# A change to a kernel

A Trainium2 kernel in raw Bass. Each change is traced through the code before it is run; then its result is given, and at the end why.

## The inputs

From the reference program:

~~~python
D_MODEL = 1024
BATCH = 1
SEQ = 512
DEPTH = 1
GRID_W = 64
Q_BLOCK = 128
ROPE_THETA = 10000.0
EPS = 1e-6
H_A = 8
QK_NOPE = 64
QK_ROPE = 32
V_DIM_A = 64
Q_LORA = 256
KV_LORA = 128
H_B = 8
KV_B = 2
HD_B = 64
D_FF = 4 * D_MODEL
PLE_DIM = 256
IN_SPLITS = [Q_LORA, KV_LORA + QK_ROPE, H_B * HD_B, KV_B * HD_B, KV_B * HD_B, D_MODEL, D_MODEL]
D_IN = sum(IN_SPLITS)
DEPTH_2 = 2
N_A_LAYERS = DEPTH_2 // 2
N_B_LAYERS = DEPTH_2 - N_A_LAYERS
GDN_HEADS = 8
GDN_DK = 128
GDN_DV = 128
GDN_QK_WIDTH = GDN_HEADS * GDN_DK
GDN_V_WIDTH = GDN_HEADS * GDN_DV
GDN_CONV = 4
GDN_CHUNK = 64
GDN_IN_WIDTH = 2 * GDN_QK_WIDTH + 2 * GDN_V_WIDTH + 2 * GDN_HEADS
FOX_HEADS = 16
FOX_HD = 64
FOX_WIDTH = FOX_HEADS * FOX_HD
FOX_QBLOCK = 128
KV_WIDTH = 2 * FOX_WIDTH + FOX_HEADS
D_FF_2 = int(math.ceil(8 * D_MODEL / 3 / 256) * 256)
RMS_EPS = 1e-6
_drawn_inputs = setup_inputs
def setup_inputs(seed=0):
    out = dict(first_inputs(seed))
    for name, value in second_inputs(seed + 1).items():
        if name != "x":
            out[name + "_2"] = value
    return out
def setup_inputs(seed=0):
    import zlib
    import numpy as np
    out = dict(_drawn_inputs(seed))
    spreads = {}
    factors = {'g_mix': 4.895, 'g_qa': 8.0, 'g_kva': 5.612, 'g_qn': 8.0, 'g_kn': 8.0, 'g_ple': 25.83}
    for name, (base, spread) in spreads.items():
        noise = np.random.default_rng([zlib.crc32(name.encode()), seed]).standard_normal(out[name].shape)
        drawn = base * np.exp(spread * noise) if base else spread * noise
        out[name] = __import__('jax').numpy.asarray(drawn.astype(out[name].dtype))
    for name, factor in factors.items():
        out[name] = (out[name] * factor).astype(out[name].dtype)
    return out
~~~

## The kernel

This version passes the check below. Parts that the changes do not touch are left out, as marked.

~~~python
import math
import numpy as np
P = 128
T = 512
TT = T // P
D = 1024
DT = D // P
EPS = 1e-6
GRID_W = 64
ROPE_THETA = 10000.0
HEADS = 8
NOPE, ROPE, DV_A = 64, 32, 64
# ... lines 13 to 42 left out
N_CONV = CONV_TAPS * 3 * GH
CONST_AT = {}
_col = 0
for _name, _n in [("identity", P), ("heads_of_pair", 2), ("ones", 1), ("causal_bias", P),
# ... lines 47 to 51 left out
def shape_constants():
    c = np.zeros((P, N_CONST), np.float32)
    def put(name, value):
        at, n = CONST_AT[name]
        c[:, at:at + n] = value
    row, col = np.arange(P)[:, None], np.arange(P)[None, :]
    put("identity", row == col)
# ... lines 59 to 81 left out
class Chunk:
    def __init__(self, first, i=0, per_turn=0):
        assert per_turn % 2 == 0
        self.slot = first % 2
        self.number = first + i * per_turn if per_turn else first
        self.uses = first // 2 + 1 + i * (per_turn // 2) if per_turn else first // 2 + 1
        self.first, self.i, self.per_turn = first, i, per_turn
# ... lines 89 to 92 left out
        self.place, self.at = place, at
# ... lines 94 to 117 left out
class Weights:
# ... lines 119 to 160 left out
        at = names.index(name)
# ... lines 162 to 165 left out
    def split_high(self, act, chunk):
        if chunk.first >= self.total:
            return
        width = self.width[chunk.first]
        act.wait_ge(self.loaded[chunk.slot], 16 * chunk.uses)
        if chunk.first in self.apart:
            act.wait_ge(self.products, self.apart[chunk.first][2])
        elif chunk.first >= 2:
            act.wait_ge(self.products, self.tiles_at(chunk, -1))
        self.nc.scalar.copy(self.high_of(chunk.first)[:, 0:width],
                            self.raw[:, chunk.slot, 0:width]).then_inc(self.high_ready, 1)
    def tiles_at(self, chunk, by=0):
        at = self.tiles_before[chunk.first + by]
# ... lines 179 to 192 left out
    def split_low_vector(self, dve, n):
        if n >= self.total:
            return
        width = self.width[n]
        dve.wait_ge(self.high_ready, n + 1)
        self.nc.vector.tensor_tensor(out=self.low_of(n)[:, 0:width],
                                     in0=self.raw[:, n % 2, 0:width],
                                     in1=self.high_of(n)[:, 0:width].bitcast(self.f32),
                                     op=self.sub).then_inc(self.low_ready, 1)
    def split_low_all(self, pool, name):
        first = self.start[name] + 1
        for turns, items in dict(self.plan)[name]:
# ... lines 205 to 220 left out
    def cols(matrix, kt, n, at, tiles=2):
# ... lines 222 to 302 left out
def build_program(nc, w, plan, constants, tables, out):
# ... lines 304 to 311 left out
    def place(name, at, shape, dtype=mybir.dt.float32):
        under = int(at * 256)
        if under == 0:
            with nc.sbuf_tensor(name, shape, dtype) as tensor:
                return tensor
        with nc.sbuf_tensor(name + "_under", [P, under], mybir.dt.float32), nc.sbuf_tensor(name, shape, dtype) as tensor:
            return tensor
    def stage(label, at=None):
        return Stage(nc, label, place, at)
    with ctx:
        weights = Weights(nc, enter, plan, w["weights"])
        const = enter(nc.sbuf_tensor("const", [P, N_SMALL_CONST], f32))
        gains = enter(nc.sbuf_tensor("gains", [P, N_GAINS], f32))
        conv = enter(nc.sbuf_tensor("conv", [P, N_CONV], f32))
        x = enter(nc.sbuf_tensor("x_stream", [P, DT, T], f32))
        square_sum = enter(nc.sbuf_tensor("square_sum", [P, T], f32))
        psum = enter(nc.psum_tensor("psum", [P, 8, T], f32))
# ... lines 329 to 331 left out
        identity, ones = constant("identity"), constant("ones")
# ... lines 333 to 335 left out
        def product(bank, w_parts, a_parts, first, last):
            (wh, wl), (ah, al) = w_parts, a_parts
            nc.tensor.matmul(bank, wh, ah, start=first, stop=False)
            nc.tensor.matmul(bank, wh, al, start=False, stop=False)
            return nc.tensor.matmul(bank, wl, ah, start=False, stop=last)
        def product_by_parts(pe, k, banks, w_parts, x_parts, high_done, low_done):
            (wh, wl), (xh, xl) = w_parts, x_parts
            columns = [(bank, slice(m * P, (m + 1) * P)) for m, bank in enumerate(banks)]
            pe.wait_ge(high_done, k + 1)
            for bank, sl in columns:
                nc.tensor.matmul(psum[:, bank, :], wh[:, k, sl], xh, start=k == 0, stop=False)
                nc.tensor.matmul(psum[:, bank, :], wl[:, k, sl], xh, start=False, stop=False)
            pe.wait_ge(low_done, k + 1)
            for bank, sl in columns:
                last = nc.tensor.matmul(psum[:, bank, :], wh[:, k, sl], xl, start=False, stop=k == DT - 1)
# ... lines 351 to 358 left out
        def front(gates, split, q_a, k_a, v_a, qk_b, v_b):
# ... lines 360 to 379 left out
            with stage("front", 152) as s:
                entry = NextEntry(s, "mixer", lambda t: gain("g_mix", t), split, factor, 6, 7, squares)
                latent_stat, head_stat = s.sbuf("latent_stat", [P, 3, 2 * TT], f32), s.sbuf("head_stat", [P, 3, 6 * TT * 2], f32)
# ... lines 383 to 399 left out
                with nc.Block() as block:
                    @block.sync
                    def _(sp):
# ... lines 403 to 409 left out
                        sp.dma_start(conv[:], w["conv"]).then_inc(conv_in, 16)
# ... lines 411 to 414 left out
                    def _(pe):
# ... lines 416 to 429 left out
                                    last = nc.tensor.matmul(psum[:, 6, at:at + 1], source[:, j * P:(j + 1) * P], ones, start=True, stop=True)
                            last.then_inc(latent_summed, 1)
                        def latent_spreads():
                            pe.wait_ge(latent_inverted, 1)
# ... lines 434 to 441 stand in the diff
                            for j in range(TT):
                                at = 16 + (n * TT + j) * 2
                                last = nc.tensor.matmul(psum[:, 6, at:at + 2], squares[:, n % 2, j * P:(j + 1) * P],
                                                        constant("heads_of_pair"), start=True, stop=True)
                            last.then_inc(head_summed, 1)
                        def spread_heads(n):
# ... lines 448 to 452 left out
                            for j in range(TT):
                                at = (n * TT + j) * 2
                                for half in range(2):
                                    last = nc.tensor.matmul(psum[half * HD_B:(half + 1) * HD_B, 6 + n % 2, j * P:(j + 1) * P],
                                                            head_stat[:, 2, at + half:at + half + 1].broadcast_to([P, HD_B]),
                                                            identity, start=True, stop=True)
# ... lines 459 to 467 left out
                        whole_tile(c0 + 1, 0, 2, split)
# ... lines 469 to 475 left out
                        for m in range(4, 9):
                            if m % 2 == 0:
                                chunk_ready(c0 + m // 2)
                            whole_tile(c0 + m // 2, m % 2, free(m), split)
# ... lines 480 to 485 left out
                        whole_tile(c0 + 4, 1, free(9), split)
# ... lines 487 to 491 left out
                        for n in range(Q_TILES):
                            bank = free(first_q + n)
                            for k in range(2):
                                last = product(psum[:, bank, :], [y[:, k, n * P:(n + 1) * P] for y in parts],
# ... lines 496 to 498 left out
                        for j in range(TT):
                            last = nc.tensor.transpose(psum[:, 7, j * P:(j + 1) * P], values[:, j * P:(j + 1) * P], identity)
# ... lines 501 to 513 left out
                        for g in range(n_gates):
                            if g % 2 == 0:
                                chunk_ready(gate_chunk + g // 2)
                            whole_tile(gate_chunk + g // 2, g % 2, free(first_gate + g), split)
# ... lines 518 to 520 left out
                    def _(act):
# ... lines 522 to 539 left out
                        nc.scalar.activation(latent_stat[:, 1, :], latent_stat[:, 0, :], ACT.Sqrt).then_inc(latent_root, 1)
# ... lines 541 to 587 left out
                    def _(dve):
# ... lines 589 to 591 left out
                        def low(c):
                            weights.split_low_vector(dve, c)
# ... lines 594 to 630 left out
                        for tile, size in ((0, Q_LORA), (1, KV_LORA)):
                            at = slice(TT * tile, TT * (tile + 1))
                            nc.vector.tensor_scalar(latent_stat[:, 0, at], psum[:, 6, TT * (1 + tile):TT * (2 + tile)], 1.0 / size, EPS,
                                                    ALU.mult, ALU.add).then_inc(latent_mean, 1)
                        dve.wait_ge(latent_root, 1)
                        nc.vector.reciprocal(latent_stat[:, 2, :], latent_stat[:, 1, :]).then_inc(latent_inverted, 1)
# ... lines 637 to 659 left out
                        for n in range(Q_TILES):
                            bank = (first_q + n) % 4
                            dve.wait_ge(weights.products, first_q + n + 1)
                            if n < n_q:
                                for side, rows in enumerate((lower, upper)):
                                    last = nc.vector.tensor_scalar(q_a[0:NOPE, 2 * n + side, :], psum[rows, bank, :], DQ_A ** -0.5, None,
                                                                   ALU.mult)
                            else:
                                last = nc.vector.tensor_copy(q_rope[:, n - n_q, :], psum[:, bank, :])
# ... lines 669 to 698 left out
        def attention(label, pairs, out_split, forget=False, prob=None, decayed=None, at=None):
# ... lines 700 to 702 left out
            with stage(label, at) as s:
# ... lines 704 to 722 left out
                with nc.Block() as block:
                    @block.tensor
                    def _(pe):
# ... lines 726 to 742 left out
                        def turn(u):
# ... lines 744 to 746 left out
                            for kt in range(blocks(u)):
                                last = nc.tensor.transpose(psum[:, 4 + u % 2, kt * P:(kt + 1) * P],
                                                           prob_tiles[:, u % 6, kt * P:(kt + 1) * P], identity)
# ... lines 750 to 818 left out
                    def _(act):
                        if forget:
                            nc.scalar.copy(identity_16[:], identity).then_inc(bias_ready, 1)
# ... lines 822 to 888 left out
        def whole_tile(chunk, m, bank, split):
            high, low = weights.parts(Chunk(chunk), DT)
            sl = slice(m * P, (m + 1) * P)
            for k in range(DT):
                last = product(psum[:, bank, :], (high[:, k, sl], low[:, k, sl]),
                               (split[:, 0, k, :], split[:, 1, k, :]), k == 0, k == DT - 1)
            last.then_inc(weights.products, 1)
        class NextEntry:
            def __init__(self, s, prefix, gain_at, split, factor, sum_bank, spread_bank, squares=None, root=True):
                self.gain_at, self.split, self.factor, self.squares, self.root_taken = gain_at, split, factor, squares, root
                self.sum_bank, self.spread_bank = sum_bank, spread_bank
# ... lines 900 to 905 left out
            def high(self, act, k):
                nc.scalar.activation(self.split[:, 0, k, :], x[:, k, :], ACT.Copy, scale=self.gain_at(k)).then_inc(self.high_done, 1)
# ... lines 908 to 947 left out
                for j in range(TT):
                    last = nc.tensor.matmul(psum[:, self.sum_bank, j:j + 1], square_sum[:, j * P:(j + 1) * P], ones,
                                            start=True, stop=True)
                last.then_inc(self.summed, 1)
# ... lines 952 to 959 stand in the diff
                nc.scalar.activation(self.stat[:, 1, :], self.stat[:, 0, :], ACT.Sqrt).then_inc(self.rooted, 1)
            def copy_factor(self, act):
                act.wait_ge(self.spread, 1)
                nc.scalar.copy(self.factor[:], psum[:, self.spread_bank, :]).then_inc(self.factor_ready, 1)
# ... lines 964 to 973 left out
        class Merge:
# ... lines 975 to 995 left out
            def scalar(self, act):
                weights.split_high(act, Chunk(self.start + 1))
                for i in range(2):
                    weights.split_high(act, Chunk(self.start + 2 * i + 2))
                    for m in range(4):
                        act.wait_ge(self.summed, 4 * i + m + 1)
                        nc.scalar.activation(self.merged[:, 0, 4 * i + m, :], self.part[:, 0, m, :], ACT.Copy,
                                             scale=0.5).then_inc(self.high_ready, 1)
                    weights.split_high(act, Chunk(self.start + 2 * i + 3))
            def vector(self, dve):
# ... lines 1006 to 1017 left out
                weights.split_low_vector(dve, self.start + 1)
                for i in range(2):
                    for m in range(4):
                        gate(i, 0, m)
                    weights.split_low_vector(dve, self.start + 2 * i + 2)
# ... lines 1023 to 1030 left out
                    weights.split_low_vector(dve, self.start + 2 * i + 3)
        class MixerOut:
# ... lines 1033 to 1037 left out
            def tensor(self, pe):
# ... lines 1039 to 1045 left out
                for t in range(2, DT):
# ... lines 1047 to 1050 left out
                    whole_tile(start + t // 2, t % 2, t % 4, merged)
# ... lines 1052 to 1058 left out
            def vector(self, dve):
# ... lines 1060 to 1062 left out
                for t in range(DT):
# ... lines 1064 to 1069 left out
                    if t % 2:
                        weights.split_low_vector(dve, self.start + t // 2 + 2)
        class Mlp:
# ... lines 1073 to 1085 left out
            def bank_of(self, half, i):
                return self.out_bank[i % 8] if half else i % 6
# ... lines 1088 to 1091 left out
            def tensor(self, pe):
                def up(half, c):
                    pe.wait_ge(weights.low_ready, self.up_chunk(half, c) + 1)
                    for m in range(2):
# ... lines 1096 to 1102 left out
                        whole_tile(self.up_chunk(half, c), m, self.bank_of(half, i), self.entry.split)
# ... lines 1104 to 1134 left out
            def scalar(self, act):
                weights.split_high(act, Chunk(self.start + 2))
                for half in range(2):
                    for i in range(self.half_tiles):
# ... lines 1139 to 1144 left out
                        nc.scalar.activation(self.relu[:, i % 2, :], psum[:, self.bank_of(half, i), :], ACT.Relu).then_inc(self.rectified, 1)
# ... lines 1146 to 1162 left out
            def vector(self, dve):
# ... lines 1164 to 1176 left out
                weights.split_low_vector(dve, self.start + 2)
                for half in range(2):
                    for i in range(self.half_tiles):
# ... lines 1180 to 1189 left out
                        if i % 2 and n > 1:
                            weights.split_low_vector(dve, self.up_chunk(half, i // 2) + 2)
                    if half == 1:
                        self.embedding.low(dve)
                    for c in range(self.half_chunks - 1):
                        weights.split_low_vector(dve, self.down_chunk(half, c) + 2)
                    if half == 0:
# ... lines 1197 to 1200 left out
                        weights.split_low_vector(dve, self.down_chunk(0, self.half_chunks - 1) + 2)
                for m in range(DT + 2):
# ... lines 1203 to 1209 left out
                    if m == 5:
                        weights.split_low_vector(dve, self.embedding.start + 1)
        class Embedding:
# ... lines 1213 to 1236 left out
            def keep(self, act, m):
                act.wait_ge(weights.products, weights.tiles_before[self.start] + m + 1)
                nc.scalar.activation(self.kept[:, m, :], psum[:, Mlp.out_bank[m], :], ACT.Copy, scale=0.5).then_inc(self.read, 1)
        class PleGate:
# ... lines 1241 to 1249 left out
            def tensor(self, pe):
                bank = Mlp.out_bank
# ... lines 1252 to 1254 left out
                for k in range(DT):
                    product_by_parts(pe, k, bank[0:2], (high, low), (self.entry.split[:, 0, k, :], self.entry.split[:, 1, k, :]),
# ... lines 1257 to 1261 left out
                for t in range(2, DT):
# ... lines 1263 to 1266 left out
                    whole_tile(self.start + t // 2, t % 2, bank[t % 4], self.entry.split)
# ... lines 1268 to 1289 left out
            def vector(self, dve):
                weights.split_low_vector(dve, self.start + 1)
# ... lines 1292 to 1294 left out
                for t in range(DT + 2):
# ... lines 1296 to 1301 left out
                    if t == 0:
                        weights.split_low_vector(dve, self.start + 2)
# ... lines 1304 to 1316 left out
                    if t % 2 and 1 < t < DT - 1:
                        weights.split_low_vector(dve, self.start + t // 2 + 2)
        class FinalEntry:
            sum_bank, factor_bank, residual_bank = 6, 7, 6
# ... lines 1321 to 1336 left out
            def first_high(self, act, t):
                if t == 0:
                    act.wait_ge(self.gains_ready, 1)
                nc.scalar.activation(self.first_split[:, 0, t, :], x[:, t, :], ACT.Copy,
# ... lines 1341 to 1391 left out
                nc.vector.reciprocal(inverted, self.stat[:, 4:6, :]).then_inc(self.inverted, 1)
            def roots(self, act):
                act.wait_ge(self.steps, 4)
                nc.scalar.activation(self.stat[:, 4:6, :], self.stat[:, 0:2, :], ACT.Sqrt).then_inc(self.rooted, 1)
# ... lines 1396 to 1408 stand in the diff
                nc.scalar.copy(self.factor, psum[:, self.factor_bank, :]).then_inc(self.factor_ready, 1)
            def copy_residual_factor(self, act):
                act.wait_ge(self.residual_spread, 1)
                nc.scalar.copy(self.residual_factor, psum[:, self.residual_bank, :]).then_inc(self.residual_ready, 1)
# ... lines 1413 to 1430 left out
        class Closing:
# ... lines 1432 to 1445 left out
            def tensor(self, pe):
# ... lines 1447 to 1454 left out
                    last = nc.tensor.matmul(psum[:, self.out_bank[1], j:j + 1], self.squares[:, (DT - 1) % 2, j * P:(j + 1) * P], ones,
                                            start=True, stop=True)
                last.then_inc(self.summed, 1)
# ... lines 1458 to 1465 stand in the diff
            def square(self, act, m):
                act.wait_ge(weights.products, self.last_tiles + m + 1)
                if m >= 3:
# ... lines 1469 to 1471 left out
                if m < 2:
                    nc.scalar.activation(self.saved_tiles[:, m, :], psum[:, self.out_bank[m], :], ACT.Copy,
# ... lines 1474 to 1537 left out
        class TokenClosing:
# ... lines 1539 to 1546 left out
            def turn_x(self, pe, j):
                if j >= 1:
                    pe.wait_ge(self.x_kept, j)
                for m in range(DT):
                    last = nc.tensor.transpose(psum[:, 6 + m // 4, m % 4 * P:(m % 4 + 1) * P], x[:, m, j * P:(j + 1) * P], identity)
# ... lines 1552 to 1612 left out
        class Projection:
# ... lines 1614 to 1618 left out
            def tensor(self, pe):
                start, split, before, out_bank = self.start, self.split, self.before, self.closing.out_bank
                def free(bank):
                    if before is not None:
                        before.wait_bank(pe, bank)
                    return bank
# ... lines 1625 to 1635 left out
                for c in range(1, self.chunks):
                    pe.wait_ge(weights.low_ready, start + c + 1)
                    for m in range(2):
                        whole_tile(start + c, m, free(out_bank[2 * c + m]), split)
# ... lines 1640 to 1651 left out
            def vector(self, dve):
                weights.split_low_vector(dve, self.start + 1)
                for c in range(self.chunks):
# ... lines 1655 to 1657 left out
                    if c + 2 <= self.chunks:
                        weights.split_low_vector(dve, self.start + c + 2)
                    if c + 2 == self.chunks:
                        weights.split_low_vector(dve, self.closing.next_chunk)
                self.closing.vector(dve)
        class GatedFeedForward:
# ... lines 1664 to 1673 left out
            def bank_of(f):
                return 2 * (f % 3)
            def sync(self, sp):
                weights.load_for(sp, self.label)
            def tensor(self, pe):
                start, f_tiles, split, bank_of, hidden = self.start, self.f_tiles, self.entry.split, self.bank_of, self.hidden
# ... lines 1680 to 1682 left out
                whole_tile(start + 2, 0, bank_of(2), split)
                self.entry.spread_factor(pe)
                whole_tile(start + 2, 1, bank_of(2) + 1, split)
                for f in range(3, f_tiles):
                    pe.wait_ge(weights.low_ready, start + f + 1)
                    pe.wait_ge(self.gate_ready, f - 2)
                    whole_tile(start + f, 0, bank_of(f), split)
                    pe.wait_ge(self.inner_ready, f - 2)
                    whole_tile(start + f, 1, bank_of(f) + 1, split)
# ... lines 1692 to 1747 left out
            def vector(self, dve):
                start, f_tiles, entry = self.start, self.f_tiles, self.entry
                weights.split_low_vector(dve, start + 2)
# ... lines 1751 to 1754 left out
                weights.split_low_vector(dve, start + 3)
                dve.wait_ge(entry.factor_ready, 1)
                for f in range(f_tiles):
                    bank = self.bank_of(f)
# ... lines 1759 to 1761 left out
                    nc.vector.tensor_tensor(out=self.gate[:, f % 2, :], in0=psum[:, bank, :], in1=entry.factor[:],
# ... lines 1763 to 1772 left out
                    nc.vector.scalar_tensor_tensor(out=self.inner[:, f % 2, :], in0=self.gated[:, f % 2, :], scalar=0.5,
                                                   in1=psum[:, bank + 1, :], op0=ALU.mult, op1=ALU.mult).then_inc(self.inner_ready, 1)
# ... lines 1775 to 1777 left out
                    if f >= 1:
                        weights.split_low_vector(dve, start + f + 3)
                for c in range(1, self.down_chunks - 1):
                    weights.split_low_vector(dve, start + f_tiles + c + 2)
                if not self.by_tokens:
                    weights.split_low_vector(dve, self.closing.next_chunk)
# ... lines 1784 to 1786 left out
        def copy_to(target, scale=None):
            def finish(bank, tile):
                if scale is None:
                    return nc.vector.tensor_copy(target[:, ds(tile, 1), :], psum[:, bank:bank + 1, :])
                return nc.vector.tensor_scalar(target[:, ds(tile, 1), :], psum[:, bank:bank + 1, :], scale, None, ALU.mult)
            return finish
        def gdn_project(ahead_of, split, qkv, z2, lower, columns, scratch, kept, spare, inverses):
            start = weights.start["gdn_in"]
            order = [GH + i for i in range(GH)] + [i for i in range(GH)] + [2 * GH + i for i in range(GH)]
            n_tiles = len(order)
            z_chunk = start + 1 + n_tiles // 2
            NH = TT * GH
            to_rows, solver_rows, inverse_out, inverse_t_out, inverse_in, rows_out = kept
            inverse, inverse_t = inverses
            def chunk_of(o):
                return start + o // 2 + (1 if o >= 2 else 0)
            def tile_done(o):
# ... lines 1804 to 1810 stand in the diff
                decay = s.sbuf("decay", [P, GH, P], f32)
                grown = s.sbuf("grown", [P, 2, GH, P], f32)
                masks = s.sbuf("masks", [P, 2, P], f32)
                gate_gain = place("gate_gain", 153, [P, P])
# ... lines 1815 to 1823 left out
                (bank_free, tap_done, convolved, tanh_ready, activated, z_read, squared, rows_summed, rows_logged, logs_turned, selector_ready, consts_in, col_dve, col_act, col_pe,
                 rows_written, diff_ready, diff_exp, kk_done, lower_ready, solver_in, made, taken, eye_in, rows_at) = [s.sem(n) for n in (
                    "bank_free", "tap_done", "convolved", "tanh_ready", "activated", "z_read", "squared", "rows_summed", "rows_logged", "logs_turned", "selector_ready", "consts_in",
# ... lines 1827 to 1843 left out
                with nc.Block() as block:
                    @block.sync
                    def _(sp_):
# ... lines 1847 to 1857 left out
                        for n in range(TT):
                            if n >= 2:
                                sp_.wait_ge(diff_ready, n - 1)
                            sp_.dma_start(grown[:, n % 2, :, :].rearrange("p h t -> p (h t)"),
                                          to_rows[0, n * GH:(n + 1) * GH, :].rearrange("(o h) t -> o (h t)", o=1).broadcast_to([P, GH * P])
# ... lines 1863 to 1899 left out
                    def _(pe):
# ... lines 1901 to 1910 left out
                        def turn_logs(side):
                            pe.wait_ge(rows_logged, side + 1)
                            for n in range(TT):
                                last = nc.tensor.transpose(psum[:, log_bank[side], n * P:(n + 1) * P],
                                                           row_logs[:, side, n * P:(n + 1) * P], identity)
# ... lines 1916 to 1943 left out
                        for k in range(DT):
                            product_by_parts(pe, k, (2, 3), (high, low), (split[:, 0, k, :], split[:, 1, k, :]),
                                             entry.high_done, entry.low_done)
# ... lines 1947 to 1954 stand in the diff
                                    last = nc.tensor.transpose(psum[:, 4, j * 2 * GH:(j + 1) * 2 * GH], ba_rows[:, j * P:(j + 1) * P],
                                                               identity[0:2 * GH, 0:2 * GH])
                                last.then_inc(ba_turned, 1)
                            if o == GH + 2:
                                row_sums(0)
                            if o == GH + 4:
# ... lines 1961 to 1963 left out
                                nc.tensor.matmul(psum[:, 4, 3 * NH:4 * NH], ones.broadcast_to([P, P]), g, start=True, stop=True).then_inc(col_pe, 1)
                            if o == GH + 5:
                                pe.wait_ge(col_dve, 8)
                                nc.tensor.transpose(psum[0:NH, 5, P:2 * P], R1, identity).then_inc(col_pe, 1)
# ... lines 1968 to 1973 left out
                        for side in range(2):
                            for half in range(2):
# ... lines 1976 to 1978 left out
                                for j in range(TT):
                                    if half == 0:
                                        if side == 0:
                                            pe.wait_ge(bank_free, n_tiles - 3 + j)
# ... lines 1983 to 1985 left out
                                    for k in range(4):
                                        a = 4 * half + k
                                        token = [split[:, n, a, j * P:(j + 1) * P] for n in range(2)]
                                        last = product(psum[:, gate_banks[side][j], :], token, [p[:, k, :] for p in parts], a == 0, a == DT - 1)
# ... lines 1990 to 1992 left out
                                if side == half == 0:
                                    pe.wait_ge(col_dve, 12)
                                    nc.tensor.transpose(psum[0:NH, 5, 3 * P:4 * P], R2, identity).then_inc(col_pe, 1)
                    @block.scalar
                    def _(act):
# ... lines 1998 to 2010 left out
                        for o in range(n_tiles):
                            tile = order[o]
                            act.wait_ge(weights.products, tile_done(o))
                            if o < 2:
# ... lines 2015 to 2026 stand in the diff
                                i = o - 1 if o <= GH else o - 5
                                act.wait_ge(activated, i + 1)
                                nc.scalar.activation(squares_of(i), qkv[:, order[i], :], ACT.Square).then_inc(squared, 1)
# ... lines 2030 to 2047 left out
                        for side in range(2):
                            weights.split_high(act, Chunk(z_chunk + 2 + 2 * side))
                            for j in range(TT):
                                o = n_tiles + TT * side + j
# ... lines 2052 to 2055 left out
                                nc.scalar.activation(tanh[:, o % 2, :], psum[:, gate_banks[side][j], :], ACT.Tanh, scale=0.5).then_inc(tanh_ready, 1)
# ... lines 2057 to 2072 left out
                    def _(dve):
                        ahead.vector(dve)
                        weights.split_low_vector(dve, start + 1)
                        entry.factors(dve)
                        weights.split_low_vector(dve, start + 2)
                        entry.operand(dve)
                        weights.split_low_vector(dve, start + 3)
# ... lines 2080 to 2102 left out
                        def solve(j):
# ... lines 2104 to 2112 left out
                            nc.vector.tensor_tensor(out=part, in0=M[:, j, j + 1:SOLVE].unsqueeze(2).broadcast_to([P, rest, done]),
                                                    in1=X[:, j, 0:done].unsqueeze(1).broadcast_to([P, rest, done]), op=ALU.mult).then_inc(made, 1)
# ... lines 2115 to 2117 left out
                        def column_step(o):
                            if o == 4:
# ... lines 2120 to 2123 left out
                                nc.vector.tensor_tensor(out=y[:, :, GH:2 * GH], in0=ba[:, :, GH:2 * GH],
                                                        in1=head_row[:, 1, :].unsqueeze(1).broadcast_to([P, TT, GH]), op=ALU.add).then_inc(col_dve, 1)
# ... lines 2126 to 2130 left out
                            if o == GH + 3:
# ... lines 2132 to 2134 left out
                                nc.vector.scalar_tensor_tensor(out=per_chunk(g), in0=sp[:, :, GH:2 * GH], scalar=-1.0,
                                                               in1=head_row[:, 2, :].unsqueeze(1).broadcast_to([P, TT, GH]),
# ... lines 2137 to 2165 left out
                        beside = {n_tiles - 2: (0, 1), n_tiles - 1: (2, 3)}
                        for o in range(n_tiles):
                            tile = order[o]
                            dve.wait_ge(tap_done, o + 1)
                            for tap in (2, 1, 0):
                                back = 3 - tap
                                if tap < 2:
# ... lines 2173 to 2179 stand in the diff
                                entry.residual(dve, o - 2)
                            for step in beside.get(o, ()):
                                solve(step)
# ... lines 2183 to 2191 stand in the diff
                        for step in range(8, 14):
                            solve(step)
                        weights.split_low_vector(dve, z_chunk + 2)
# ... lines 2195 to 2203 left out
                        weights.split_low_vector(dve, z_chunk + 3)
                        for side in range(2):
                            for j in range(TT):
                                o = n_tiles + TT * side + j
                                dve.wait_ge(tanh_ready, o + 1)
                                dve.wait_ge(activated, o - 1)
                                nc.vector.scalar_tensor_tensor(out=mixed[:, o % 2, :].rearrange("p (h c) -> p h c", h=4),
                                                               in0=psum[:, gate_banks[side][j], :].rearrange("p (h c) -> p h c", h=4), scalar=0.5,
                                                               in1=gate_gain[:].unsqueeze(1).broadcast_to([P, 4, P]),
                                                               op0=ALU.mult, op1=ALU.mult).then_inc(z_read, 1)
                                dve.wait_ge(z_read, TT * side + j + 1)
                                nc.vector.scalar_tensor_tensor(out=z2[:, j, side * T:(side + 1) * T], in0=tanh[:, o % 2, :], scalar=1.0,
                                                               in1=mixed[:, o % 2, :], op0=ALU.add, op1=ALU.mult).then_inc(activated, 1)
                            if side == 0:
                                weights.split_low_vector(dve, z_chunk + 4)
        class GdnChain:
            def __init__(self, s, qkv, z2, lower, columns, kept, spare, inverses, split):
# ... lines 2221 to 2243 left out
                def column(c, n, half):
                    at = n * GH + 4 * half
                    return c[:, at:at + 4].unsqueeze(2).broadcast_to([P, 4, P])
                def bank(job):
                    return job_of[job] % 8
                def result(job):
                    return psum[:, bank(job), :].rearrange("p (h c) -> p h c", h=4)
                def wait_job(engine, job):
                    engine.wait_ge(done, job_of[job] + 1)
                def tensor(pe):
# ... lines 2254 to 2259 left out
                    def keys_turned(n):
                        for half in range(2):
                            b = take(("kt", n, half), (kd_ready, 2 * n + half + 1))
                            for i, h in enumerate(half_heads[half]):
                                last = nc.tensor.transpose(psum[:, b, i * P:(i + 1) * P], of(GH, h, n), identity)
                            last.then_inc(done, 1)
                    def values_turned(n):
                        for half in range(2):
                            b = take(("vt", n, half), (bv_ready, 2 * n + half + 1))
                            for i, h in enumerate(half_heads[half]):
                                last = nc.tensor.transpose(psum[:, b, i * P:(i + 1) * P], of(2 * GH, h, n), identity)
# ... lines 2271 to 2361 left out
                    def turn(n):
                        for half in range(2):
                            pe.wait_ge(gated, 2 * n + half + 1)
                            b = take(("turn", n, half), (turn_low, 2 * n + half + 1))
                            for i, h in enumerate(half_heads[half]):
                                last = nc.tensor.transpose(psum[:, b, i * P:(i + 1) * P], z2[:, n, h * P:(h + 1) * P], identity)
# ... lines 2368 to 2399 left out
                def sync(sp):
# ... lines 2401 to 2403 left out
                    for n in range(TT):
# ... lines 2405 to 2408 left out
                        sp.dma_start(grown[:].rearrange("p h t -> p (h t)"),
                                     to_rows[1, n * GH:(n + 1) * GH, :].rearrange("(o h) t -> o (h t)", o=1).broadcast_to([P, GH * P])
# ... lines 2411 to 2417 left out
                def scalar(act):
# ... lines 2419 to 2425 left out
                    def first_copy(n):
                        for p in range(2):
# ... lines 2428 to 2431 left out
                            nc.scalar.copy(y5[z:z + SOLVE, :, :], psum[z:z + SOLVE, bank(("y5", n, p)), 0:GH * SOLVE]
                                           .rearrange("p (h c) -> p h c", h=GH)).then_inc(y5_ready, 1)
                    def second_copy(n):
# ... lines 2435 to 2437 left out
                        nc.scalar.copy(y6[64:P, :, :], psum[64:P, bank(("y6", n, 0)), :].rearrange("p (h c) -> p h c", h=GH)
# ... lines 2439 to 2491 left out
                def vector(dve):
# ... lines 2493 to 2521 left out
                    def level5(n):
                        for p, name in ((0, "u5"), (0, "t5"), (1, "u5")):
# ... lines 2524 to 2526 left out
                            source = psum[rows, bank((name, n, p)), 0:GH * SOLVE].rearrange("p (h c) -> p h c", h=GH)
                            target = inverse_t[rows, n, :, z:z + SOLVE] if name == "u5" else inverse[rows, n, :, 0:SOLVE]
                            nc.vector.tensor_scalar(target, source, -1.0, None, ALU.mult).then_inc(u5_ready, 1)
                    def level6(n):
                        wait_job(dve, ("u6", n, 0))
                        nc.vector.tensor_scalar(inverse_t[0:64, n, :, 64:P], psum[0:64, bank(("u6", n, 0)), :]
# ... lines 2533 to 2643 left out
        class ForgetIn:
# ... lines 2645 to 2658 left out
            def chunk_of(self, o):
                return self.start + (o // 2 if o < 4 else o // 2 + 1)
            def tile_done(self, o):
                return weights.tiles_before[self.chunk_of(o)] + o % 2 + 1
# ... lines 2663 to 2669 left out
            def tensor(self, pe):
# ... lines 2671 to 2681 left out
                for o in range(4, 2 * DT):
                    if o % 2 == 0:
                        pe.wait_ge(weights.low_ready, self.chunk_of(o) + 1)
# ... lines 2685 to 2688 left out
                    whole_tile(self.chunk_of(o), o % 2, self.banks[o % 6], split if o < DT else self.query_split)
# ... lines 2690 to 2707 left out
            def scalar(self, act):
# ... lines 2709 to 2728 left out
                for h in range(FOX_HEADS):
                    act.dma_start(self.minus_c[:, h, :], self.kept[h:h + 1, :].broadcast_to([P, T])).then_inc(self.minus_c_in, 16)
# ... lines 2731 to 2784 left out
        gates, split = place("gates", 0, [P, 2 * DT, T]), place("split", 32, [P, 2, DT, T], f32r)
# ... lines 2786 to 2799 left out
        late, factor = place("late_squares", 136, [P, DT, T]), place("factor2", 152, [P, T])
# ... lines 2801 to 2853 left out
        def projection(s, label, layer, entry, operand, before=None):
# ... lines 2855 to 2858 left out
        def feed_forward(s, layer, entry, before, following=None, next_chunk=None, next_squares=None):
# ... lines 2860 to 2966 left out
~~~

## The check

Each version is built for the chip and then run in the instruction-level simulator with its race detector on. The run must end, and the outputs must be finite and agree with the reference within bounds. A version can fail by a data race, a semaphore race, a deadlock, NaN or inf, wrong values, a read of memory that it has not written, or a refusal by the build. The simulator fills memory that was never written with NaN and refuses most reads of bytes that still belong to an earlier tile.

## Change 1, to the kernel above

~~~diff
--- before.py
+++ after.py
@@ -434,8 +434,8 @@
                             for tile in range(2):
                                 for j in range(TT):
                                     at = TT * tile + j
-                                    last = nc.tensor.matmul(psum[:, 4 + tile, j * P:(j + 1) * P],
-                                                            latent_stat[:, 2, at:at + 1].broadcast_to([P, P]), identity, start=True, stop=True)
+                                    last = nc.tensor.transpose(psum[:, 4 + tile, j * P:(j + 1) * P],
+                                                            latent_stat[:, 2, at:at + 1].broadcast_to([P, P]), identity)
                                 last.then_inc(latent_spread, 1)
                         def head_sums(n):
                             pe.wait_ge(head_squared, n + 1)
@@ -952,8 +952,8 @@
             def spread_factor(self, pe):
                 pe.wait_ge(self.inverted, 1)
                 for j in range(TT):
-                    last = nc.tensor.matmul(psum[:, self.spread_bank, j * P:(j + 1) * P],
-                                            self.stat[:, 2, j:j + 1].broadcast_to([P, P]), identity, start=True, stop=True)
+                    last = nc.tensor.transpose(psum[:, self.spread_bank, j * P:(j + 1) * P],
+                                            self.stat[:, 2, j:j + 1].broadcast_to([P, P]), identity)
                 last.then_inc(self.spread, 1)
             def root(self, act):
                 act.wait_ge(self.mean, 1)
@@ -1396,13 +1396,13 @@
             def spread_factors(self, pe):
                 pe.wait_ge(self.inverted, 1)
                 for j in range(TT):
-                    last = nc.tensor.matmul(psum[:, self.factor_bank, j * P:(j + 1) * P],
-                                            self.stat[:, 7, j:j + 1].broadcast_to([P, P]), identity, start=True, stop=True)
+                    last = nc.tensor.transpose(psum[:, self.factor_bank, j * P:(j + 1) * P],
+                                            self.stat[:, 7, j:j + 1].broadcast_to([P, P]), identity)
                 last.then_inc(self.spread, 1)
             def spread_residual(self, pe):
                 for j in range(TT):
-                    last = nc.tensor.matmul(psum[:, self.residual_bank, j * P:(j + 1) * P],
-                                            self.stat[:, 6, j:j + 1].broadcast_to([P, P]), identity, start=True, stop=True)
+                    last = nc.tensor.transpose(psum[:, self.residual_bank, j * P:(j + 1) * P],
+                                            self.stat[:, 6, j:j + 1].broadcast_to([P, P]), identity)
                 last.then_inc(self.residual_spread, 1)
             def copy_factor(self, act):
                 act.wait_ge(self.spread, 1)
@@ -1458,8 +1458,8 @@
                 pe.wait_ge(self.inverted, 1)
                 bank = self.out_bank[1]
                 for j in range(TT):
-                    last = nc.tensor.matmul(psum[:, bank, j * P:(j + 1) * P], self.stat[:, 2, j:j + 1].broadcast_to([P, P]),
-                                            identity, start=True, stop=True)
+                    last = nc.tensor.transpose(psum[:, bank, j * P:(j + 1) * P], self.stat[:, 2, j:j + 1].broadcast_to([P, P]),
+                                            identity)
                 last.then_inc(self.spread, 1)
             def load_roots(self, act):
                 nc.scalar.activation(self.stat[:, 3, 0:1], ones, ACT.Sqrt)
@@ -1804,7 +1804,12 @@
                 return weights.tiles_before[chunk_of(o)] + o % 2 + 1
             def gate_done(side, j):
                 return weights.tiles_before[z_chunk + 2 * side + 1] + j + 1
-            gate_banks = ((0, 1, 2, 3), (4, 6, 7, 5))
+            def bank_of(o):
+                return o if o < 4 else 5 if o == 4 else (o - 1) % 4
+            gate_banks = ((3, 0, 1, 2), (4, 6, 7, 5))
+            highs_behind, lows_behind = [
+                dict([(1, start + 4), (o, start + 5), (5, start + 6), (8, start + 7)] +
+                     [(late, chunk_of(late) + 2) for late in range(11, n_tiles, 2)]) for o in (2, 3)]
             with stage("gdn_in", 133) as s:
                 mixed, tanh = spare[:, 0:2, :], spare[:, 2:4, :]
                 row_logs = s.sbuf("row_logs", [P, 2, T], f32)
@@ -1947,8 +1952,9 @@
                         for o in range(4, n_tiles):
                             if o % 2 == 0:
                                 pe.wait_ge(weights.low_ready, chunk_of(o) + 1)
-                            pe.wait_ge(bank_free, o - 3)
-                            whole_tile(chunk_of(o), o % 2, o % 4, split)
+                            if o > 4:
+                                pe.wait_ge(bank_free, o - 4)
+                            whole_tile(chunk_of(o), o % 2, bank_of(o), split)
                             if o == 4:
                                 pe.wait_ge(ba_ready, 1)
                                 for j in range(TT):
@@ -2015,12 +2021,10 @@
                                 act.wait_ge(first_scaled, o + 1)
                             if o >= 2:
                                 act.wait_ge(activated, o - 1)
-                            nc.scalar.activation(mixed[:, o % 2, :], psum[:, o % 4, :], ACT.Copy,
+                            nc.scalar.activation(mixed[:, o % 2, :], psum[:, bank_of(o), :], ACT.Copy,
                                                  scale=conv[:, tile + 3 * n_tiles:tile + 3 * n_tiles + 1]).then_inc(tap_done, 1)
-                            if o in (1, 3):
-                                weights.split_high(act, Chunk(chunk_of(o + 2) + 2))
-                            if o % 2 and o >= 7:
-                                weights.split_high(act, Chunk(chunk_of(o) + 2))
+                            if o in highs_behind:
+                                weights.split_high(act, Chunk(highs_behind[o]))
                             act.wait_ge(bank_free, o + 1)
                             nc.scalar.activation(tanh[:, o % 2, :], mixed[:, o % 2, :], ACT.Tanh, scale=0.5).then_inc(tanh_ready, 1)
                             if 1 <= o <= GH or GH + 5 <= o < 2 * GH + 5:
@@ -2173,7 +2177,7 @@
                                     dve.wait_ge(convolved, 2 * o + back - 1)
                                 at = tile + tap * n_tiles
                                 nc.vector.scalar_tensor_tensor(
-                                    out=mixed[:, o % 2, back:T], in0=psum[:, o % 4, 0:T - back], scalar=conv[:, at:at + 1],
+                                    out=mixed[:, o % 2, back:T], in0=psum[:, bank_of(o), 0:T - back], scalar=conv[:, at:at + 1],
                                     in1=mixed[:, o % 2, back:T], op0=ALU.mult, op1=ALU.add).then_inc(bank_free if tap == 0 else convolved, 1)
                             column_step(o)
                             if 2 <= o < DT + 2:
@@ -2183,9 +2187,8 @@
                             dve.wait_ge(tanh_ready, o + 1)
                             nc.vector.scalar_tensor_tensor(out=qkv[:, tile, :], in0=tanh[:, o % 2, :], scalar=1.0, in1=mixed[:, o % 2, :],
                                                            op0=ALU.add, op1=ALU.mult).then_inc(activated, 1)
-                            c = chunk_of(o) + 2
-                            if o % 2 and o >= 2:
-                                weights.split_low_vector(dve, c)
+                            if o in lows_behind:
+                                weights.split_low_vector(dve, lows_behind[o])
                         for step in range(4, 8):
                             solve(step)
                         query_rows()
~~~

### Trace

1. Inventory of the diff.
- `latent_spreads`: matmul against `identity` becomes `nc.tensor.transpose`, banks 4 and 5, operand `latent_stat[:, 2, at:at + 1]` broadcast.
- `NextEntry.spread_factor`, `FinalEntry.spread_factors`, `spread_residual` and the `Closing` spread: same replacement, banks `spread_bank`, 7, 6 and `out_bank[1]`.
- `gdn_project`: new `bank_of(o)`, `gate_banks` side 0 becomes (3, 0, 1, 2), new dicts `highs_behind` and `lows_behind`.
- PE loop over o: the wait on `bank_free` goes from `o - 3` to `o - 4`, and disappears for o = 4. The bank is `bank_of(o)`.
- ACT and DVE taps read `bank_of(o)`. The high and low weight splits follow the two dicts.

2. Does the transpose give the same values? The old form is in.T @ identity with in = one column broadcast to [128, 128], so out[m, n] = stat[n]. The Trainium skill's tensor engine page gives a PE transpose as `out = in.T @ identity`, which is the same product. The shapes are [128, 128] in, identity [128, 128], output 128 columns. The kernel's other transposes, such as `turn_x`, write `psum` from an SBUF operand with the same `identity`. A step of 0 in the free dimension was already read by the old matmul. PSUM is f32, so the half-word rule for narrow transposes does not apply.

3. Do accumulation bits change? Each old matmul was `start=True, stop=True`, and nothing accumulated onto these columns. Each transpose overwrites its own 128 columns. The semaphore increment remains on the last instruction, and matmuls complete in program order. These hunks raise no fault in the printed code. `spread_heads` has a 64-partition output and is untouched.

4. Banks by hand, with `return o if o < 4 else 5 if o == 4 else (o - 1) % 4`.
- o = 0, 1, 2, 3 take banks 0, 1, 2, 3.
- o = 4 takes bank 5.
- o = 5, 6, 7, 8 take banks 0, 1, 2, 3.
- o = 9, 10, 11, 12 take banks 0, 1, 2, 3.
- The last, o = 23, takes 22 % 4 = 2.
`n_tiles` is 3 * GH = 24, as `order` has three groups of 8.

5. Is bank 5 free for tile 4? The `bank_free` wait is gone for it. Its previous occupant is behind left-out lines, 1916 to 1943 among them. That stays undecided. Later users of bank 5 that are printed: R1 goes to `psum[0:NH, 5, P:2 * P]` after tile 13. By then PE has waited `bank_free` >= 9, beyond tile 4's count of 5.

6. What does `bank_free` count? DVE increments it once per tile, on tap 0, the last reader of the PSUM bank. After tile t is read the count is t + 1. ACT's own read of the bank comes earlier, and `tap_done` orders it before the DVE taps.

7. Tiles 5 to 8 against `pe.wait_ge(bank_free, o - 4)`.
- o = 5, bank 0, earlier tile 0: needs 1, waits 1.
- o = 8, bank 3, earlier tile 3: needs 4, waits 4.
The distance is five tiles here, because tile 4 went aside to bank 5. These four are exact.

8. Tile 9. Its bank is 0, whose earlier tile is 5, so it needs 6. It waits for 9 - 4 = 5. That only says tile 4's taps, in bank 5, are done. Is tile 5 covered by something else? Between tile 8 and tile 9 on PE there is no other wait: the `o == 4` branch is skipped, `o == GH + 2` is 10, and 9 is odd, so there is no `low_ready` wait. At o = 8 PE waits `low_ready` for chunk start + 5. `lows_behind` places that split at DVE's o = 3, so it orders only tile 3 and earlier.

9. Could the activation or the weight chain close it? Chunk start + 5's high split is at ACT's o = 2, before ACT reads tile 5. `whole_tile` waits for nothing itself. Thus PE's `start` matmul of tile 9 into bank 0 is unordered with ACT's `nc.scalar.activation(mixed[:, o % 2, :], psum[:, bank_of(o), :]` for o = 5, and with the three DVE taps of tile 5. The PSUM page says two engines on one bank and quadrant at once collide, and nothing arbitrates.

10. Middle trips.
- o = 10, bank 1, earlier tile 6: needs 7, waits 6. `low_ready` for start + 6 is issued after DVE's tile 5, which gives 6 only. It is unordered too.
- o = 13, bank 0, earlier tile 9: needs 10, waits 9. Chunk start + 7's low follows DVE's tile 8, so it gives 9.
- The last, o = 23, bank 2, earlier tile 19: needs 20, waits 19.
The row sums and column steps in left-out lines may cover some later tiles, but not tile 9.

11. The gate tiles. Side 0, j = 0 is bank 3 and waits `n_tiles - 3 + j` = 21. The last tile in bank 3 is 20 (19 % 4 = 3), which needs 21. For j = 3, bank 2, tile 23 needs 24 and waits 24. These are right, and they show the distance of o - 3 that tiles from 9 onward need.

12. Do the moved splits deadlock? ACT at o = 2 splits chunk start + 5, and waits for products through chunk start + 3, tiles 4 and 5. Tile 5 needs `bank_free` 1, already given. At o = 5, start + 6 waits for tiles 6 and 7, whose `bank_free` waits reach 3. At o = 8, start + 7 waits for tiles 8 and 9, needing 5. For odd o from 11, `chunk_of(o) + 2` waits for tile o itself. PE passes `ba_ready` after tile 4. Who increments it is left out, and if ACT did so after o = 2 a cycle would follow. No printed line shows that.

13. Are all chunks split, in order? Lows: start + 4 at o = 1, + 5 at 3, + 6 at 5, + 7 at 8, + 8 at 11, and so on to + 14 at 23. The highs are the same, with + 5 at 2. None is skipped or repeated, so `low_ready` and `high_ready` counts stay consistent.

14. Weighing. The transposes and the split order hold as far as printed. The short `bank_free` wait from tile 9 on leaves PE's write of bank 0 unordered with ACT's and DVE's reads of tile 5, on every schedule. Bank 5 at tile 4 and the producer of `ba_ready` are open but unproven. The forecast is a data race in PSUM, met first at tile 9. Wrong values would be its consequence if the race detector did not stop the run.

Verdict before the run: it fails with a data race (chance of passing: 4 in 100).

### Result

The version failed with a data race.

~~~text
PsumBankConflict: PSUM bank conflict (core 0): Activation READ(psum) and the earlier PE WRITE(psum) both use PSUM bank 0, partitions 0-31, and nothing orders them: the earlier instruction is PE instruction #3799 and engine Activation is only synchronized with PE instructions through #3724.
Prior Instruction I-5860 :  PE Matmult out=[dt.float32@psum_set:[[4096, 128], [1, 512]]] in=[dt.float32r@split_set:[[8192, 128], [1, 512]], dt.float32r@weights_low_set+2176:[[4096, 128], [1, 128]]] start_tensor_calc=False stop_tensor_calc=False tile_size=(128, 128) tile_position=(0, 0) 
Current Instruction I-7047 : ACT Activation wait:S[gdn_in_activated]>=4 out=[dt.float32@gdn_spare_set+512:[[2048, 128], [1, 512]]] in=[dt.float32@psum_set:[[4096, 128], [1, 512]], 0, dt.float32@conv_set+85:[[96, 128], [1, 1]], 0] func=ActivationFunctionType.Copy  update:S[gdn_in_tap_done]++1
~~~

## Trying a fix

Step 8 found this fault. `gdn_in_activated` >= 4 and column 85 mark ACT's read of tile 5. PE #3799 minus #3724 is 75: 72 products for tiles 6 to 8, then tile 9's third, into bank 0. From tile 9 the wait needs `o - 3`.

~~~diff
--- before.py
+++ after.py
@@ -1954,5 +1954,5 @@
                                 pe.wait_ge(weights.low_ready, chunk_of(o) + 1)
                             if o > 4:
-                                pe.wait_ge(bank_free, o - 4)
+                                pe.wait_ge(bank_free, o - 4 if o < 9 else o - 3)
                             whole_tile(chunk_of(o), o % 2, bank_of(o), split)
                             if o == 4:
~~~

Tile 9 now waits for 6, tile 10 for 7 and tile 23 for 20, each the count after the last tap of its bank's earlier tile. Tiles 5 to 8 keep `o - 4`. No cycle appears: ACT's split at o = 8 needs tile 9, which needs only tile 5's taps. The risk left is a later fault that this one hid, such as left-out users of bank 5 or of the banks after the new gate order. Chance of passing: 85 in 100.

The patched version passed the check.

The pass confirms that the longer wait clears the reported conflict and that no other fault shows in the simulator; the patched version was not run on a chip. It cures the fault. It gives up the extra tile that PE could run ahead from tile 9 on, and keeps bank 5 for tile 4, the moved splits and the transposes. The transposes and the splits were not tested alone.

## Why change 1 failed

A bank may be refilled only after the last tap of the tile that held it, and the distance to that tile follows from `bank_of(o)`: five for tiles 5 to 8, four again from tile 9. Before the change, `o % 4` with `o - 3` matched a distance of four throughout.

A chip could be harmed: the PSUM page of the Trainium skill says that TensorE and ScalarE on one bank and quadrant at the same time are not arbitrated and raise a collision. Even without overlap, tile 9 could replace tile 5's values before they are read (not run).

The trace in hindsight. The forecast was right. Steps 8 and 9 decided it and hold. Step 5's list of later bank 5 users is short, since R2 and the side 1 gate tile use it too. Steps 5 and 12 left bank 5's earlier occupant and the producer of `ba_ready` open behind left-out lines. The patched version keeps both as they are and passes, so in the simulator neither is a fault, and the transposes of steps 2 and 3 raise none there too. The short wait of step 10 at tile 10 is the same fault. At tile 13 `bank_free` and `low_ready` both stop at 9, but a wait in the left-out lines before the product with `g` at `o == GH + 4` may order it. Step 10's counts for tile 23 are right but show no race: at o = 22 PE waits `low_ready` for chunk start + 12, which `lows_behind` places after DVE's taps of tile 19. The repair's `o - 3` gives each of them its full count.

To carry over. When one tile of a rotating bank scheme is moved aside, recompute the reuse distance for each tile and check each free-count wait against the previous tile of that same bank. Include the first tile after the longer distance has ended.
